# A change to a kernel

A Trainium2 kernel in Tile. Each change is traced through the code before it is run; then its result is given, and at the end why.

## The inputs

From the reference program:

~~~python
D_MODEL = 1024
BATCH = 1
SEQ = 256
DEPTH = 1
CHUNK = 64
N_HEADS_A = 4
HEAD_DIM_A = 64
WIDTH_A = N_HEADS_A * 2 * HEAD_DIM_A
Q_BLOCK = 128
N_HEADS_B = 8
HEAD_DIM_B = 64
WIDTH_B = N_HEADS_B * HEAD_DIM_B
N_PREV_CHUNKS = 8
REL_CLIP = 128
IN_COLS = 3 * WIDTH_A + 3 * WIDTH_B + 2 * D_MODEL
N_EXPERTS = 32
TOP_K = 4
D_FF = 1024
SWIGLU_ALPHA = 1.702
SWIGLU_LIMIT = 7.0
EXPERT_BLOCK = 128
DEEPNORM_ALPHA = (2 * DEPTH) ** 0.25
DEEPNORM_BETA = (8 * DEPTH) ** -0.25
LN_EPS = 1e-5
DEPTH_2 = 2
CONV_DIM = D_MODEL // 2
CONV_WIDTH = 3
HG_HEADS = 4
HG_DK = 128
HG_DV = (D_MODEL // 2) // HG_HEADS
HG_FDIM = HG_HEADS * HG_DK
HG_WIDTH = HG_HEADS * HG_DV
SB_HEADS = 16
SB_HEAD_DIM = D_MODEL // SB_HEADS
SB_WIDTH = SB_HEADS * SB_HEAD_DIM
D_FF_2 = 4 * D_MODEL
N_EVEN = (DEPTH_2 + 1) // 2
N_ODD = DEPTH_2 // 2
AB_IN = 3 * CONV_DIM + 2 * HG_FDIM + 2 * HG_WIDTH
AB_MIX = CONV_DIM + HG_WIDTH
EPS = 1e-6
_drawn_inputs = setup_inputs
def setup_inputs(seed=0):
    out = dict(first_inputs(seed))
    for name, value in second_inputs(seed + 1).items():
        if name != "x":
            out[name + "_2"] = value
    return out
def setup_inputs(seed=0):
    import zlib
    import numpy as np
    out = dict(_drawn_inputs(seed))
    spreads = {}
    factors = {'b_gate': 8.0,
     'lambda_q1': 24.707,
     'lambda_k1': 3.845,
     'lambda_q2': 4.682,
     'lambda_k2': 6.963,
     'subln_w': 5.234,
     'rel_bias': 8.0,
     'w_branch_b': 2.9,
     'b_router': 8.0,
     'b_exp_in': 8.0,
     'b_exp_out': 8.0,
     'norm_mix_2': 4.687,
     'norm_mlp_2': 23.16,
     'hg_norm_2': 64.0,
     'lb_logits_2': 7.597,
     'q_norm_2': 200.0,
     'k_norm_2': 200.0,
     'w_qkv_2': 8.0,
     'w_out_c_2': 8.0}
    for name, (base, spread) in spreads.items():
        noise = np.random.default_rng([zlib.crc32(name.encode()), seed]).standard_normal(out[name].shape)
        drawn = base * np.exp(spread * noise) if base else spread * noise
        out[name] = __import__('jax').numpy.asarray(drawn.astype(out[name].dtype))
    for name, factor in factors.items():
        out[name] = (out[name] * factor).astype(out[name].dtype)
    return out
~~~

## The kernel

This version passes the check below. Parts that the changes do not touch are left out, as marked.

~~~python
import math
from contextlib import ExitStack, contextmanager
import concourse.bass as bass
import concourse.tile as tile
from concourse import mybir
from concourse.bass import ds
from concourse._compat import with_exitstack
F32 = mybir.dt.float32
F32R = mybir.dt.float32r
I32 = mybir.dt.int32
U32 = mybir.dt.uint32
AF = mybir.ActivationFunctionType
ALU = mybir.AluOpType
AX = mybir.AxisListType
ET = mybir.EngineType
D = 1024
NE = 32
CAP = 64
ALPHA = 2.0 ** 0.25
LAM_INIT = 0.8 - 0.6 * math.exp(0.0)
NEG = -1.0e30
class Fill:
    def __init__(self):
        self.q = []
        self.rate = 1.0
        self.due = 0.0
    def add(self, g):
        self.q.append(g)
    def tick(self):
        self.due += self.rate
        while self.due >= 1.0:
            self.due -= 1.0
            self.one()
    def one(self):
        while self.q:
            try:
                next(self.q[0])
                return True
            except StopIteration:
                self.q.pop(0)
        return False
    def drain(self):
        while self.one():
            pass
        self.due = 0.0
class Spare:
    def __init__(self, first, second):
        self.first, self.second = first, second
    def __getitem__(self, key):
        _, r, c = key
        if r == 0:
            return self.first[:, c]
        q = c.start // 1024
        return self.second[q][:, c.start - 1024 * q:c.stop - 1024 * q]
# ... lines 55 to 61 left out
):
    nc = tc.nc
    V, S, G, T = nc.vector, nc.scalar, nc.gpsimd, nc.tensor
    PSUM = bass.MemoryType.PSUM
    const = ctx.enter_context(tc.tile_pool(name="const", bufs=1))
    act = ctx.enter_context(tc.tile_pool(name="act", bufs=1))
    ring = ctx.enter_context(tc.tile_pool(name="ring", bufs=3))
    wsp = ctx.enter_context(tc.tile_pool(name="wsp", bufs=2))
    t2 = ctx.enter_context(tc.tile_pool(name="t2", bufs=8))
    accp = ctx.enter_context(tc.tile_pool(name="accp", bufs=5))
    sm = ctx.enter_context(tc.tile_pool(name="sm", bufs=10))
    pp = ctx.enter_context(tc.tile_pool(name="pp", bufs=4, space=PSUM))
    dram = ctx.enter_context(tc.tile_pool(name="dram", bufs=1, space=bass.MemoryType.DRAM))
    def bank(name="bank", tag="b"):
        return pp.tile([128, 512], F32, tag=tag, name=name)
    def tmp(name, n=512, dt=F32):
        return t2.tile([128, 512], dt, tag="t", name=name)[:, :n]
    def small(name, n=32):
        return sm.tile([128, 64], F32, tag="m", name=name)[:, :n]
    def dump(name, ap):
        if dbg is not None and name in dbg:
            nc.sync.dma_start(dbg[name], ap)
    def bc_rows(src, n):
        return bass.AP(tensor=src.tensor, offset=src.offset, ap=[[0, 128], [1, n]])
    def rows_of(src, n, w=128):
        return bass.AP(tensor=src.tensor, offset=src.offset, ap=[[w, n], [1, w]])
# ... lines 88 to 91 left out
    x_tm = act.tile([128, 2, 1024], F32, name="x_tm")
    h1 = act.tile([128, 2, 1024], F32, name="h1")
    bcs = act.tile([128, 2, 1024], F32, name="bcs")
# ... lines 95 to 98 left out
    ident = const.tile([128, 128], F32, name="ident")
# ... lines 100 to 102 left out
    def wload(src, shape_str, pool=None, parts=1, pin=False, **kw):
        s = (pool or ring).tile([128, 4096], F32, tag="w", name="w")
        n = 1
        for d in src.shape[1:]:
            n *= d
        view = s[:, 0:n].rearrange(shape_str, **kw)
        k = src.shape[1] // parts
        for i in range(parts):
            ins = nc.sync.dma_start(view[:, i * k:(i + 1) * k], src[:, i * k:(i + 1) * k])
            mark["SP"] = ins.ins
            if pin:
                tc.keep_in_program_order(ins)
        return view
    def wcols(w, c0, ncol, k0=0, kc=8, pool=None, parts=1, pin=False):
        return wload(w[k0 * 128:(k0 + kc) * 128, c0:c0 + ncol].rearrange("(k p) n -> p k n", p=128),
                     "p (k n) -> p k n", k=kc, pool=pool, parts=parts, pin=pin)
# ... lines 119 to 123 left out
    raw1, raw2, rb = [accp.tile([128, 512], F32, tag="a", name=n) for n in ("raw1", "raw2", "rb")]
# ... lines 125 to 139 left out
    zero = const.tile([128, 1], F32, name="zero")
    V.memset(zero, 0.0)
    mhalf = const.tile([128, 1], F32, name="mhalf")
    V.memset(mhalf, -0.5)
    def rsqrt(dst, src, eps, scale=1.0):
        n = dst.shape[1]
        v, y, u = small("rsq_v", n), small("rsq_y", n), small("rsq_u", n)
        V.tensor_scalar(v, src, scale, eps, op0=ALU.mult, op1=ALU.add)
        V.tensor_scalar(u.bitcast(I32), v.bitcast(I32), 1, None, op0=ALU.arith_shift_right)
        V.tensor_scalar(y.bitcast(I32), u.bitcast(I32), -1.0, 1597463007.0, op0=ALU.mult, op1=ALU.add)
        for i in range(3):
            V.tensor_tensor(u, y, y, op=ALU.mult)
            V.scalar_tensor_tensor(u, v, -0.5, u, op0=ALU.mult, op1=ALU.mult)
            V.scalar_tensor_tensor(dst if i == 2 else y, u, 1.5, y, op0=ALU.add, op1=ALU.mult)
    def rsqrt_g(dst, src, eps, scale=1.0):
        n = dst.shape[1]
        v = small("rsq_v", n)
        V.tensor_scalar(v, src, scale, eps, op0=ALU.mult, op1=ALU.add)
        mark["G"] = G.tensor_tensor(dst, v, mhalf.to_broadcast([128, n]), op=ALU.pow).ins
    def stats(src, t, mv, name):
        st = small(name + "st", 12).rearrange("p (a k) -> p a k", a=2)
        for a in range(2):
            V.bn_stats(st[:, a, :], src[:, a * 512:(a + 1) * 512])
        return V.bn_aggr(mv[:, t, :], st).ins
    def split(hi, lo, src):
        mark["S"] = S.copy(hi, src).ins
        mark["V"] = V.tensor_tensor(lo, src, hi.bitcast(F32), op=ALU.subtract).ins
        return mark["V"]
    def two(a, c):
        return a[:, c:c + 2, :].rearrange("p a t -> p (a t)")
    def fm(src, evac, name, c0=0, n=8, tag="b"):
        for c in range(c0, c0 + n, 2):
            p = bank(name, tag)
            for t in range(2):
                for cc in range(2):
                    T.transpose(p[:, cc * 256 + t * 128:cc * 256 + (t + 1) * 128], src(t, c + cc), ident)
            last = evac(c, p)
            if c == c0:
                mark["first"] = last
        return last
    def evac_affine(xh, xl, g, b, keep=None):
        def f(c, p):
            v = tmp("aff") if keep is None else two(keep, c)
            S.activation(v[:, 0:256], p[:, 0:256], AF.Identity, bias=b[:, c:c + 1], scale=g[:, c:c + 1])
            V.tensor_scalar(v[:, 256:512], p[:, 256:512], g[:, c + 1:c + 2], b[:, c + 1:c + 2],
                            op0=ALU.mult, op1=ALU.add)
            if xh is not None:
                return split(two(xh, c), two(xl, c), v)
        return f
    hold, ready, deferred = [], [], []
    def wsplit(ws, k, n0):
        if ready:
            return ready.pop(0)
        wh = wsp.tile([128, 2, 512], F32R, tag="wh", name="wh")
        wl = wsp.tile([128, 2, 512], F32R, tag="wl", name="wl")
        with ExitStack() as held:
            for ins in hold.pop(0) if hold else ():
                held.enter_context(tc.issue_after(ins))
            split(wh, wl, ws[:, k:k + 2, n0:n0 + 512])
        return wh, wl
    def gemm_a(xh, xl, wk, outs, first=True, last=True):
        n = len(wk)
        for i in range(0, n, 2):
            ws, k, n0, _ = wk[i]
# ... lines 204 to 233 left out
    def whole(ws, n0=0, ks=range(8)):
        return [(ws, k, n0, k) for k in ks]
    def gemm_wide(ah, al, tiles, outs, side=iter(()), done=lambda n, t: None, cut=False):
        for i, (ws, c) in enumerate(tiles):
            if i == len(tiles) - 1:
                gemm_tail(ah, al, ws, c, outs, first=i == 0, done=done, cut=cut)
                return
            for n in range(2):
                gemm_a(ah, al, [(ws, k, 512 * n, c + k) for k in range(4)], outs[n], first=i == 0, last=False)
            next(side, None)
            fill.drain()
    def pieces(n, t, split=True):
        return [slice(0, 256), slice(256, 512)] if split and n == 1 and t == 1 else [slice(0, 512)]
# ... lines 247 to 266 left out
    def banks(name):
        return [bank(name, "g") for _ in range(2)]
    st1 = ExitStack()
    st2 = ExitStack()
    ring2 = st2.enter_context(tc.tile_pool(name="ring2", bufs=4, reuse_waits="tile"))
    ring3 = st2.enter_context(tc.tile_pool(name="ring3", bufs=1, reuse_waits="tile"))
    p1 = st1.enter_context(tc.tile_pool(name="p1", bufs=1))
    bias_b0 = p1.tile([128, 5, 256], F32, name="bias")
    xhl = ring2.tile([128, 2, 8, 256], F32R, tag="w", name="xhl")
    ohl = ring2.tile([128, 2, 2, 4, 256], F32R, tag="w", name="ohl")
    qk = ring2.tile([128, 4096], F32, tag="w", name="qk")
    vab = ring2.tile([128, 4096], F32, tag="w", name="vab")
    wa_t1 = ring3.tile([128, 2, 4, 512], F32, tag="w", name="wa")
# ... lines 280 to 282 left out
    def bias_b(h):
        return bias_b0[:, h] if h < 5 else bias_b1[:, h - 5]
# ... lines 285 to 296 left out
    vT0 = const.tile([128, 16], F32, name="vT0")
# ... lines 298 to 303 left out
    def spread(*srcs, eng=nc.sync):
        for i, v in enumerate(srcs):
            n = 2048 // len(srcs)
            eng.dma_start(bflat[:, i * n:(i + 1) * n], bc_rows(v, n))
    slot_i = const.tile([128, 64], F32, name="slot_i")
    G.iota(slot_i, pattern=[[1, 64]], base=0, channel_multiplier=0, allow_small_or_imprecise_dtypes=True)
    def qk_block(ws, i):
        o = banks("qkp")
        end = gemm_b(xh, xl, ws, 0, o)
        for m in range(2):
            dst = two(qkT[:, i], 2 * m)
            if i % 2 == 0:
                moved = S.activation(dst, o[m], AF.Copy, scale=0.125)
            else:
                moved = S.copy(dst, o[m])
        return end, moved.ins
    def v_block(ws, dst):
        o = banks("vp")
        gemm_a(xh, xl, whole(ws), o)
        for t in range(2):
            S.copy(dst[:, t], o[t])
# ... lines 325 to 327 left out
    with tc.issue_after(first_end):
        vT = const.tile([128, 128], F32, name="vT")
# ... lines 330 to 332 left out
        abT = const.tile([128, 96], F32, name="abT")
# ... lines 334 to 337 left out
    with tc.issue_after(after_v):
# ... lines 339 to 341 left out
        extd = dram.tile([8, 384], F32, name="extd")
# ... lines 343 to 347 left out
    with tc.issue_after(after_v), tc.issue_after(after_s):
        u_lt = const.tile([128, 128], F32, name="u_lt")
        V.tensor_scalar(u_lt, jp[:, 0:128], 0.0, None, op0=ALU.is_gt)
        ones = const.tile([128, 128], F32, name="ones")
# ... lines 352 to 356 left out
    with tc.issue_after(after_v), tc.issue_after(first_move):
        lam = const.tile([128, 1], F32, name="lam")
# ... lines 359 to 364 left out
        sub8 = const.tile([128, 1], F32, name="sub8")
        V.tensor_scalar(sub8, vT[:, 100:101], 1.0 - LAM_INIT, None, op0=ALU.mult)
    rtoe = h1.rearrange("p t n -> p (t n)").rearrange("p (h k) -> p h k", h=8)
    def softmax_pair(s, ps, bias_aps, nk, l, slope=1.0):
        for c in range(2):
            V.scalar_tensor_tensor(s[:, c, :nk], bias_aps[c], slope, ps[c][:, :nk], op0=ALU.mult, op1=ALU.add)
        m = small("smx", 2)
        V.tensor_reduce(m, s[:, :, :nk], axis=AX.X, op=ALU.max)
        nm_ = small("nm", 2)
        V.tensor_scalar(nm_, m, -1.0, None, op0=ALU.mult)
        for c in range(2):
            S.activation(s[:, c, :nk], s[:, c, :nk], AF.Exp, bias=nm_[:, c:c + 1], accum_out=l[:, c:c + 1])
    def scores(a, h, t):
        nk = 128 * (t + 1)
        ps = []
        for c in range(2):
            p = bank("sc")
            T.matmul(p[:, :nk], qkT[64 * c:64 * c + 64, a, h, t * 128:(t + 1) * 128],
                     qkT[64 * c:64 * c + 64, a + 1, h, 0:nk], start=True, stop=True)
            ps.append(p)
        return nk, ps
    def chain_a():
        ss = [small("ss", 4) for _ in range(2)]
        units = [(t, h) for t in range(2) for h in range(4)]
        held = {}
# ... lines 390 to 402 left out
        def second(u):
            t, h = u
            s = held.pop(u)
            p = bank("aT")
            for kt in range(t + 1):
                T.transpose(p[:, kt * 128:(kt + 1) * 128], s[:, 0, kt * 128:(kt + 1) * 128], ident)
            aT = tmp("aT", 256)
            S.copy(aT[:, :128 * (t + 1)], p[:, :128 * (t + 1)])
            held[u] = s, aT
        def third(u):
            t, h = u
            s, aT = held.pop(u)
            o = bank("oa")
            for kt in range(t + 1):
                T.matmul(o[:, 0:128], aT[:, kt * 128:(kt + 1) * 128], vA[:, kt, h * 128:(h + 1) * 128],
                         start=kt == 0, stop=kt == t)
            V.tensor_copy(oA[:, t, h * 128:(h + 1) * 128], o[:, 0:128])
            S.activation(s[:, 1, 0:128], o[:, 0:128], AF.Square, accum_out=ss[t][:, h:h + 1])
        def fin(t):
            r4 = small("r4", 4)
            rsqrt(r4, ss[t], 1e-5, 1.0 / 128.0)
            o3 = oA[:, t].rearrange("p (h d) -> p h d", h=4)
            V.tensor_tensor(o3, o3, r4[:, :, None].to_broadcast([128, 4, 128]), op=ALU.mult)
            p = bank("oaT")
            for h in range(4):
                T.transpose(p[:, h * 128:(h + 1) * 128], oA[:, t, h * 128:(h + 1) * 128], ident)
            v = tmp("oaS")
            V.tensor_scalar(v, p, sub8, None, op0=ALU.mult)
            split(ohl[:, 0, 0, :, t * 128:(t + 1) * 128], ohl[:, 0, 1, :, t * 128:(t + 1) * 128],
                  v.rearrange("p (h q) -> p h q", h=4))
        for i in range(len(units) + 2):
            if i < len(units):
                first(units[i])
                yield
            if 0 < i <= len(units):
                second(units[i - 1])
            if i > 1:
# ... lines 440 to 446 left out
    def chain_b():
        pT, held = {}, {}
        def first(j, t):
            nk, ps = scores(2, j, t)
            s = tmp("sB").rearrange("p (c k) -> p c k", c=2)
            l, r = small("l", 2), small("r", 2)
            softmax_pair(s, ps, [bias_b(2 * j + c)[:, 256 - nk:256] for c in range(2)], nk, l)
            V.reciprocal(r, l)
            for c in range(2):
                V.tensor_scalar(s[:, c, :nk], s[:, c, :nk], r[:, c:c + 1], None, op0=ALU.mult)
            held[j, t] = s
# ... lines 458 to 470 left out
        def third(j, t):
            if t:
                o = bank("ob")
                for c in range(2):
                    h = 2 * j + c
                    T.matmul(o[64 * c:64 * c + 64, 0:256], vB[:, 0, h * 64:(h + 1) * 64], pT[j][c][:, 0, :],
                             start=True, stop=False)
                    T.matmul(o[64 * c:64 * c + 64, 128:256], vB[:, 1, h * 64:(h + 1) * 64], pT[j][c][:, 1, 128:256],
                             start=False, stop=True)
                split(ohl[:, 1, 0, j, :], ohl[:, 1, 1, j, :], o[:, 0:256])
        units = [(j, t) for j in range(4) for t in range(2)]
        for i in range(len(units) + 2):
            if i < len(units):
                first(*units[i])
                yield
            if 0 < i <= len(units):
                second(*units[i - 1])
            if i > 1:
                third(*units[i - 2])
            yield
    silu_c = const.tile([128, 8], F32, name="silu_c")
    modT = [const.tile([128, 48], F32, name=f"modT{l}") for l in range(2)]
    scl = [const.tile([128, 2, 8], F32, name=f"scl{l}") for l in range(2)]
    def ada_pool(pool, kp=4):
        return [lambda i: pool.tile([128, kp, 512], F32, tag="wa", name="wa"), True, kp]
    ada_ring = [lambda i: wa_t1[:, i], True, 4]
    pending = []
    def ada(items, late=True):
# ... lines 499 to 511 left out
        def flush(h):
            if h[1] // 2 in (2, 5):
                pending.append(h)
            else:
                finish(*h)
        def load(l, j, i, pin=False):
            w = ada_ring[0](i)
            r = 128 * ada_ring[2]
            ins = nc.gpsimd.dma_start(w, ada_w_2[l, r * i:r * (i + 1), 512 * j:512 * (j + 1)]
                                      .rearrange("(k p) n -> p k n", p=128))
            if pin:
                tc.keep_in_program_order(ins)
            return w
        held, got = [], None
        for n, (l, j, tag) in enumerate(items):
            if len(held) > 2:
                flush(held.pop(0))
            if late and n == len(items) - 1:
                while held:
                    flush(held.pop(0))
                yield
            if got is None:
                got = [load(l, j, i, True) for i in range(2)]
                yield
            kp = ada_ring[2]
            acc = accp.tile([128, 512], F32, tag="a", name="adacc")
            nxt = []
            for i in range(8 // kp):
                g_ = got[i]
                G.tensor_tensor(g_, g_, silu_c[:, kp * i:kp * i + kp, None].to_broadcast([128, kp, 512]), op=ALU.mult)
                if kp == 4:
# ... lines 543 to 548 left out
                if i + 2 < 8 // kp:
                    got.append(load(l, j, i + 2))
                elif ada_ring[1] and n + 1 < len(items):
                    nxt.append(load(*items[n + 1][0:2], i + 2 - 8 // kp))
            got = nxt or None
            held.append((l, j, acc, tag))
            yield
# ... lines 556 to 558 left out
    def finish_rows(last=False):
        if last:
            late_rows.extend(gate_row(*h) for h in drain(iter(())))
        while late_rows:
            late_rows.pop(0)()
    def gate_cols(j):
        return gate[:, j // 6, 512 * (j % 2):512 * (j % 2) + 512]
    def gate_row(l, j, acc, tag):
        p = bank("ada", tag)
        g = gate_cols(j)
        keep(T.matmul(p, ones, acc, start=True, stop=True))
        return lambda: V.tensor_tensor(g, g, p, op=ALU.add)
    def drain_into(side):
        for _ in side:
            pass
    def drain(side):
        drain_into(side)
        taken = list(pending)
        pending.clear()
        return taken
# ... lines 579 to 603 left out
    rr = const.tile([128, 2, 32], F32, name="rr")
    gw = const.tile([128, 2, 32], F32, name="gw")
    cnt = const.tile([128, 32], F32, name="cnt")
    wr = const.tile([128, 8, 32], F32, name="wr")
    brt = const.tile([128, 32], F32, name="brt")
# ... lines 609 to 646 left out
    def evac_plain(c, p):
        split(two(xh, c), two(xl, c), p)
    fm(lambda t, c: mg[:, t, c * 128:(c + 1) * 128], evac_plain, "mT")
    wo = [wcols(w_out[0], 0, 1024, k0=4 * i, kc=4, pool=ring, pin=True) for i in range(2)]
    spread(ln1_g, ln1_b)
    o = [banks("wo") for _ in range(2)]
    def join(n, t):
        V.scalar_tensor_tensor(x_tm[:, t, 512 * n:512 * (n + 1)], x_tm[:, t, 512 * n:512 * (n + 1)], ALPHA, o[n][t],
                               op0=ALU.mult, op1=ALU.add)
# ... lines 656 to 658 left out
    i8 = const.tile([128, 2, 8], U32, name="i8")
    f8 = small("f8", 16).rearrange("p (t k) -> p t k", t=2)
    Mr = const.tile([128, 2, 32], F32R, name="M")
    M = Mr.bitcast(F32)
# ... lines 663 to 665 left out
    V.tensor_copy(onr, ones)
    bi = accp.tile([128, 512], F32, tag="a", name="bi")
    keep(nc.sync.dma_start(bi, b_exp_in[0].rearrange("e (q n) -> (e q) n", q=4)))
    first_acc = [(bank("pg", "g"), bank("pu", "g")) for _ in range(2)]
    def expert_bias(p, oh, q, pin=lambda i: i, halves=(0, 1)):
        for hv in halves:
            pin(T.matmul(p[64 * hv:64 * hv + 64, :], oh[:, q + hv:q + hv + 1].to_broadcast([128, 64]), bi,
                         start=True, stop=False))
    def first_bias(e, i, halves=(0, 1)):
        expert_bias(first_acc[e][i], ident[:, 4 * e:4 * e + 4], 2 * i, keep, halves)
    pl = bank("lg")
    h1T = [tmp("h1T") for _ in range(4)]
    mv = small("ln1mv", 4).rearrange("p (t k) -> p t k", t=2)
    rs = small("ln1r", 2)
    for t in range(2):
        stats(x_tm[:, t], t, mv, "ln1")
        rsqrt_g(rs[:, t:t + 1], mv[:, t, 1:2], 1e-5)
        normed = V.tensor_scalar(x_tm[:, t], x_tm[:, t], mv[:, t, 0:1], rs[:, t:t + 1], op0=ALU.subtract, op1=ALU.mult).ins
    first_bias(0, 0)
    for t in range(2):
        for hf in range(2):
            p = bank("h1T")
            for c in range(4):
                keep(T.transpose(p[:, c * 128:(c + 1) * 128], x_tm[:, t, (4 * hf + c) * 128:(4 * hf + c + 1) * 128],
                                 ident))
            if hf:
                S.copy(h1T[2 * t + 1], p)
            else:
                V.tensor_copy(h1T[2 * t], p)
        if t == 0:
            with tc.issue_after(normed):
                V.tensor_tensor(h1[:, 0], x_tm[:, 0], bcs[:, 0], op=ALU.mult)
        for k in range(8):
            keep(T.matmul(pl[:, 32 * t:32 * t + 32], h1T[2 * t + k // 4][:, (k % 4) * 128:(k % 4 + 1) * 128], wr[:, k, :], start=k == 0,
                          stop=k == 7, skip_group_check=True))
        V.tensor_tensor(lg[:, t], pl[:, 32 * t:32 * t + 32], brt, op=ALU.add)
        V.max(m8[:, t], lg[:, t])
        V.max_index(i8[:, t], m8[:, t], lg[:, t])
        V.tensor_copy(f8[:, t], i8[:, t])
        V.tensor_scalar(Mr[:, t], slot_i[:, 0:32], f8[:, t, 0:1], None, op0=ALU.is_equal)
        for j in range(1, 4):
            V.scalar_tensor_tensor(Mr[:, t], slot_i[:, 0:32], f8[:, t, j:j + 1], M[:, t],
                                   op0=ALU.is_equal, op1=ALU.add)
    with tc.issue_after(mark["G"]):
        G.tensor_tensor(h1[:, 1], x_tm[:, 1], bcs[:, 0], op=ALU.mult)
        for t in (1, 0):
            G.tensor_tensor(h1[:, t], h1[:, t], bcs[:, 1], op=ALU.add)
    dump("h1", h1)
    dump("lg", lg)
    first_bias(0, 1)
    first_bias(1, 0)
    pr = bank("rank")
    keep(T.matmul(pr[:, 0:64], ur, Mr.rearrange("p t e -> p (t e)"), start=True, stop=False, skip_group_check=True))
    keep(T.matmul(pr[:, 32:64], onr, Mr[:, 0], start=False, stop=False, skip_group_check=True))
    keep(T.matmul(pr[:, 64:96], onr, Mr[:, 0], start=False, stop=False, skip_group_check=True))
    keep(T.matmul(pr[:, 64:96], onr, Mr[:, 1], start=False, stop=True, skip_group_check=True))
    V.scalar_tensor_tensor(rr, pr[:, 0:64].rearrange("p (t e) -> p t e", t=2), 1.0, M, op0=ALU.add, op1=ALU.mult)
    V.tensor_scalar(rr, rr, -1.0, None, op0=ALU.add)
    first_bias(1, 1)
    V.tensor_copy(cnt, pr[:, 64:96])
    st1.close()
    bo = []
    def load_bo():
        for n in range(2):
            bo.append(accp.tile([128, 512], F32, tag="a", name="bo")[0:32])
            nc.gpsimd.dma_start(bo[n], b_exp_out[0, :, 512 * n:512 * (n + 1)])
    n_tile = [0]
    def w_exp(e, only2=False):
        wi = w_exp_in[0, e] if isinstance(e, int) else w_exp_in[0, ds(e, 1)].rearrange("o k n -> (o k) n")
        wo_ = w_exp_out[0, e] if isinstance(e, int) else w_exp_out[0, ds(e, 1)].rearrange("o k n -> (o k) n")
        def pick():
            if only2:
                return ring2
            m = n_tile[0]
            n_tile[0] += 1
            return (ring2, ring, ring2, ring2, ring, ring3, ring, ring2)[m % 8] if m < 119 else (
                ring, ring, ring, ring2, ring2, ring3, ring2, ring2)[(m + 1) % 8]
        def tin(i):
            return wload(wi[i * 256:(i + 1) * 256, :].rearrange("(p r) n -> p r n", r=2), "p (r n) -> p r n", r=2,
                         pool=pick(), pin=not only2 and n_tile[0] <= 8,
                         parts=2 if isinstance(e, int) and e == n_exp - 1 and i > 1 else 1)
        def tout(i):
            return wload(wo_[i * 512:(i + 1) * 512, :].rearrange("(p r) n -> p r n", r=4), "p (r n) -> p r n", r=4,
                         pool=pick(), pin=not only2 and n_tile[0] <= 8,
                         parts=4 if isinstance(e, int) and e == n_exp - 1 and i == 1 else 1)
        def spare():
            src = wi[512:768, :].rearrange("(p r) n -> p r n", r=2)
            a = x_tm.rearrange("p t n -> p (t n)")
            b = [wsp.tile([128, 1024], F32, tag="wl", name="ws") for _ in range(2)]
            keep(nc.sync.dma_start(a, src[:, 0]))
            for q in range(2):
                keep(nc.sync.dma_start(b[q], src[:, 1, 1024 * q:1024 * (q + 1)]))
            return Spare(a, b)
        if isinstance(e, int) and e == 1:
            return [lambda: tin(0), lambda: tin(1), spare, lambda: tin(3)] + [lambda i=i: tout(i) for i in range(2)]
        return [lambda i=i: tin(i) for i in range(4)] + [lambda i=i: tout(i) for i in range(2)]
    def w_all(ld):
        w = [f() for f in ld]
        return w[0:4], w[4:6]
    def gather(rank_aps, pin=lambda i: i):
        n = len(rank_aps)
        xg = wsp.tile([128, 8, 128], F32, tag="wh", name="xg")
        sel = tmp("sel", 256).rearrange("p (t s) -> p t s", t=2)
        for t in range(2):
            for a in range(n):
                mark["sel"] = V.tensor_scalar(sel[:, t, a * 64:(a + 1) * 64], slot_i, rank_aps[a][:, t:t + 1], None,
                                              op0=ALU.is_equal).ins
        w = 64 * n
        for hf in range(2):
            p = bank("xg")
            for kc in range(4):
                i, r = divmod(4 * hf + kc, 2)
                for t in range(2):
                    pin(T.matmul(p[:, kc * 128:kc * 128 + w], h1[:, t, 256 * i + r:256 * (i + 1):2], sel[:, t, 0:w],
                                 start=t == 0, stop=t == 1))
            S.copy(xg[:, 4 * hf:4 * hf + 4, 0:w], p.rearrange("p (k s) -> p k s", k=4)[:, :, 0:w])
        return xg
    def expert(xg, a, rank_ap, gate_ap, oh, tin, tout, mid=None, acc=None, sums=None):
        sd = tmp("sd", 256).rearrange("p (t s) -> p t s", t=2)
        for t in range(2):
            for d_ in range(2):
                V.tensor_scalar(sd[:, t, d_ * 64:(d_ + 1) * 64], slot_i, rank_ap[:, t:t + 1], gate_ap[:, t:t + 1],
                                op0=ALU.is_equal, op1=ALU.mult)
        p2_ = bank("sT")
        for t in range(2):
            T.transpose(p2_[:, t * 128:(t + 1) * 128], sd[:, t], ident)
        sT = tmp("sTs", 256)
        S.copy(sT, p2_[:, 0:256])
        pg_, pu_ = acc or (bank("pg", "g"), bank("pu", "g"))
        if acc is None:
            expert_bias(pg_, oh, 0)
            expert_bias(pu_, oh, 2)
        for i in range(4):
            for r in range(2):
                xs_ = xg[:, 2 * i + r, a * 64:(a + 1) * 64]
                z = i == 3 and r == 1
                for p, b0 in ((pg_, 0), (pu_, 1024)):
                    for hv in range(2):
                        up = T.matmul(p[64 * hv:64 * hv + 64, :], xs_,
                                      tin[i][:, r, b0 + hv * 512:b0 + (hv + 1) * 512], start=False, stop=z)
                if i == 0 and r == 1:
                    mark["up"] = up.ins
        last = up.ins
        if mid:
            mid()
        if sums is not None:
            with tc.issue_after(last):
                for t in range(2):
                    for j in range(2):
                        p = bank("pc", "bg"[t])
                        T.matmul(p, ident, facc[:, t, j * 512:(j + 1) * 512], start=True, stop=False)
                        sums[t, j] = p
# ... lines 818 to 830 left out
        py = bank("py")
# ... lines 832 to 863 left out
    def facc_init():
        next(ada0, None)
        with tc.issue_after(first_sel):
            for t in range(2):
                V.tensor_scalar(facc[:, t], h1[:, t], ALPHA, None, op0=ALU.mult)
    def ln2_rows():
        for i, v in enumerate((ln2_g, ln2_b)):
            for n in range(2):
                row = tmp("row")[0:1]
                nc.gpsimd.dma_start(row, rows_of(v[512 * n:512 * (n + 1)], 1, 512) if len(v.shape) == 1 else rows_of(v[0:1, 512 * n:512 * (n + 1)], 1, 512))
                p = bank("row")
                T.matmul(p, ones[0:1, :], row, start=True, stop=True)
                S.copy(x_tm[:, i, 512 * n:512 * (n + 1)], p)
    def out_bias():
        pg = bank("gT")
        for t in range(2):
            T.transpose(pg[0:32, t * 128:(t + 1) * 128], gw[:, t], ident)
        gT = tmp("gTs", 256)
        V.tensor_copy(gT[0:32], pg[0:32, 0:256])
        for t in range(2):
            for n in range(2):
                p = bank("fi")
                T.matmul(p, gT[0:32, t * 128:(t + 1) * 128], bo[n], start=True, stop=True)
                f = facc[:, t, n * 512:(n + 1) * 512]
                V.tensor_tensor(f, f, p, op=ALU.add)
    tab = const.tile([128, 2, 16], F32, name="tab")
    ti = const.tile([128, 20], I32, name="ti")
    row_f = const.tile([128, 1], F32, name="row_f")
    lbl = const.tile([128, 2, 4], F32, name="lbl")
    late = ctx.enter_context(tc.tile_pool(name="late", bufs=1, side="right"))
    u_gt = late.tile([128, 128], F32R, name="u_gt")
    zmask = late.tile([128, 128], F32R, name="zmask")
    st_m = ExitStack()
    masks = st_m.enter_context(tc.tile_pool(name="mask", bufs=1, side="right")).tile([128, 5, 128], I32, name="masks")
    def later_consts():
        G.iota(row_f, pattern=[[1, 1]], base=0, channel_multiplier=1, allow_small_or_imprecise_dtypes=True)
        nb = small("nb", 32)
        V.tensor_scalar(nb, cnt, float(CAP), None, op0=ALU.is_gt)
        for m in (2, 3):
            V.scalar_tensor_tensor(nb, cnt, float(m * CAP), nb, op0=ALU.is_gt, op1=ALU.add)
        cum = small("cum", 32)
        V.tensor_tensor_scan(cum, ones[:, 0:32], nb, 0.0, op0=ALU.mult, op1=ALU.add)
        pre = small("pre", 32)
        V.tensor_tensor(pre, cum, nb, op=ALU.subtract)
        ia = tmp("ia").rearrange("p (j e) -> p j e", j=16)
        ib = tmp("ib").rearrange("p (j e) -> p j e", j=16)
        jb = slot_i[:, 0:16, None].to_broadcast([128, 16, 32])
        V.tensor_tensor(ia, jb, pre[:, None, :].to_broadcast([128, 16, 32]), op=ALU.is_ge)
        V.tensor_tensor(ib, jb, cum[:, None, :].to_broadcast([128, 16, 32]), op=ALU.is_lt)
        V.tensor_tensor(ia, ia, ib, op=ALU.mult)
        V.tensor_tensor(ib, ia, slot_i[:, None, 0:32].to_broadcast([128, 16, 32]), op=ALU.mult)
        V.tensor_reduce(tab[:, 0], ib, axis=AX.X, op=ALU.add)
        V.tensor_tensor(ib, ia, pre[:, None, :].to_broadcast([128, 16, 32]), op=ALU.mult)
        V.tensor_reduce(tab[:, 1], ib, axis=AX.X, op=ALU.add)
        V.tensor_tensor(tab[:, 1], slot_i[:, 0:16], tab[:, 1], op=ALU.subtract)
        V.tensor_scalar(tab[:, 1], tab[:, 1], 1.0, float(CAP), op0=ALU.add, op1=ALU.mult)
        V.tensor_copy(ti[:, 0:16], tab[:, 0])
        V.tensor_copy(ti[:, 16:17], cum[:, 31:32])
        jp2 = tmp("jp2", 128, I32)
        G.iota(jp2, pattern=[[1, 128]], base=0, channel_multiplier=-1)
        V.tensor_scalar(u_gt, jp2, 0.0, None, op0=ALU.is_lt)
        V.tensor_scalar(zmask, jp2, 0.0, NEG, op0=ALU.is_le, op1=ALU.mult)
        col = tmp("col", 128, I32)
        G.iota(col, pattern=[[1, 128]], base=0, channel_multiplier=0)
        row_i = small("row_i", 1).bitcast(I32)
        G.iota(row_i, pattern=[[1, 1]], base=0, channel_multiplier=1)
        for i, sh in enumerate((4, 3, 2, 1, 0)):
            ci, ri = tmp("ci", 128, I32), small("ri", 1).bitcast(I32)
            V.tensor_scalar(ci, col, sh, None, op0=ALU.arith_shift_right)
            V.tensor_scalar(ri, row_i, sh, None, op0=ALU.arith_shift_right)
            rf = small("rf", 1)
            V.tensor_copy(rf, ri)
            V.tensor_scalar(masks[:, i, :], ci, rf, None, op0=ALU.is_equal)
        for i in range(4):
            V.tensor_tensor(masks[:, i, :], masks[:, i, :], masks[:, i + 1, :], op=ALU.subtract)
            V.tensor_tensor(masks[:, i, :], masks[:, i, :], u_lt, op=ALU.mult)
        lb = small("lb", 12).rearrange("p (a c) -> p a c", a=3)
        lmx = small("lmx", 4)
        lt = vT[:, 88:100].rearrange("p (a c) -> p a c", a=3)
        V.tensor_tensor(lmx, lt[:, 0], lt[:, 1], op=ALU.max)
        V.tensor_tensor(lmx, lmx, lt[:, 2], op=ALU.max)
        V.tensor_tensor(lb, lt, lmx[:, None, :].to_broadcast([128, 3, 4]), op=ALU.subtract)
        S.activation(lb, lb, AF.Exp)
        lsum = small("lsum", 4)
        V.tensor_tensor(lsum, lb[:, 0], lb[:, 1], op=ALU.add)
        V.tensor_tensor(lsum, lsum, lb[:, 2], op=ALU.add)
        V.reciprocal(lsum, lsum)
        V.tensor_tensor(lbl[:, 0], lb[:, 0], lsum, op=ALU.mult)
        V.tensor_scalar(lbl[:, 1], lbl[:, 0], -1.0, 1.0, op0=ALU.mult, op1=ALU.add)
    sums, xg1 = {}, []
    def after_first():
        with tc.issue_after(mark["up"]):
            xg1.append(gather([rr[:, :, 1]]))
        facc_init()
    def pairs_of(e0, e1, xg, got=None):
        for e in range(e0, e1, 2):
            nxt = None
            for a in range(2):
                ee = e + a
                ld = w_exp(ee)
                if got is not None:
                    w = got + [f() for f in ld[3:]]
                    got = None
                    tin, tout = w[0:4], w[4:6]
                else:
                    tin, tout = w_all(ld)
                if ee == 1:
                    xg = xg1.pop()
                expert(xg, a if e else 0, rr[:, :, ee], gw[:, :, ee], ident[:, 4 * ee:4 * ee + 4], tin, tout,
                       {0: after_first, 2: load_bo, 4: ln2_rows, 6: out_bias}.get(ee), first_acc[ee] if ee < 2 else None,
                       sums if ee == n_exp - 1 else None)
                if a == 0 and e + 2 < n_exp:
                    with tc.issue_after(mark["up"]):
                        nxt = gather([rr[:, :, e + 2 + b] for b in range(2)])
            xg = nxt
            if e == 0:
                later_consts()
        return xg
    xg = pairs_of(0, 20, xg)
    got = [f() for f in w_exp(20)[0:3]]
    with tc.issue_after(mark["SP"]):
        n_over = nc.values_load(ti[0:1, 16:17], min_val=0, max_val=15)
    with tc.For_i(0, n_over, 1) as it:
        eo = nc.values_load(ti[0:1, ds(it, 1)], engines=(ET.SP,), min_val=0, max_val=NE - 1)
        cur = small("cur", 2)
        V.tensor_copy(cur, tab[:, :, ds(it, 1)].rearrange("p a o -> p (a o)"))
        oh = small("oh", 32)
        V.tensor_scalar(oh, slot_i[:, 0:32], cur[:, 0:1], None, op0=ALU.is_equal)
        e4, ohc = small("e4", 4), small("ohc", 4)
        V.tensor_scalar(e4[:, 0:1], cur[:, 0:1], 4.0, None, op0=ALU.mult)
        V.tensor_scalar(e4, slot_i[:, 0:4], e4[:, 0:1], None, op0=ALU.add)
        V.tensor_scalar(ohc, e4, row_f, None, op0=ALU.is_equal)
        sel2 = small("sel2", 64).rearrange("p (t e) -> p t e", t=2)
        rk, gk = small("rk", 2), small("gk", 2)
        for src, dst in ((rr, rk), (gw, gk)):
            V.tensor_tensor(sel2, src, oh[:, None, :].to_broadcast([128, 2, 32]), op=ALU.mult)
            V.tensor_reduce(dst, sel2, axis=AX.X, op=ALU.add)
        V.tensor_scalar(rk, rk, cur[:, 1:2], None, op0=ALU.subtract)
        xo = gather([rk])
        tin, tout = w_all(w_exp(eo, only2=True))
        expert(xo, 0, rk, gk, ohc, tin, tout)
    pairs_of(20, n_exp, xg, got)
    w_ahead = [wcols(w_in_ab_2[0], 2048, 512), wcols(w_in_ab_2[0], 1536, 512), wcols(w_in_ab_2[0], 2560, 512)]
    dump("facc", facc)
    st2.close()
    xr = facc
    st3 = ExitStack()
    p3 = st3.enter_context(tc.tile_pool(name="p3", bufs=1, reuse_waits="tile"))
    xhl = p3.tile([128, 2, 8, 256], F32R, name="xhl3")
    xh, xl = xhl[:, 0], xhl[:, 1]
    def norm_fm(l, i, ws, side, tag="b", rtag="g", order=((0, 0), (0, 1), (1, 0), (1, 1)),
                early=False):
        ss = small("nss", 6).rearrange("p (t n) -> p t n", t=2)
        rs, v = small("nrs", 2), small("nv", 2)
        ps = [bank("nT", tag) for _ in range(4)]
        pb, rb = bank("rb", rtag), tmp("rb", 256)
        sp = [[wsp.tile([128, 2, 512], F32R, tag=w, name=w) for w in ("wh", "wl")] for _ in range(2)]
        ready.extend(sp)
        gates = drain(iter(()))
        rows = []
        if early:
            for q in range(2):
                keep(S.copy(sp[q][0], ws[:, 2 * q:2 * q + 2, 0:512]))
            rows.append(gate_row(*gates.pop(0)))
        for n, t in order:
            if (n, t) == order[2] and not early:
                keep(S.copy(sp[0][0], ws[:, 0:2, 0:512]))
            for cs in pieces(n, t, not early):
                cols = slice(n * 512 + cs.start, n * 512 + cs.stop)
                q = n + (cs.start > 0)
                keep(S.activation(h1[:, t, cols], xr[:, t, cols], AF.Square, scale=1.0 / 32.0,
                                  accum_out=ss[:, t, q:q + 1]))
        if not early:
            keep(S.copy(sp[1][0], ws[:, 2:4, 0:512]))
        for n, t in order:
            for c in range(4 * n, 4 * n + 4):
                keep(T.transpose(ps[c // 2][:, (c % 2) * 256 + t * 128:(c % 2) * 256 + (t + 1) * 128],
                                 xr[:, t, c * 128:(c + 1) * 128], ident))
        for t in range(2):
            nv = V.scalar_tensor_tensor(v[:, t:t + 1], ss[:, t, 0:1], 1e-6, ss[:, t, 1:2], op0=ALU.add, op1=ALU.add)
            if t == 1 and not early:
                nv = V.tensor_tensor(v[:, t:t + 1], v[:, t:t + 1], ss[:, t, 2:3], op=ALU.add)
            last = G.tensor_tensor(rs[:, t:t + 1], v[:, t:t + 1], mhalf, op=ALU.pow)
            half = slice(128 * t, 128 * (t + 1))
            keep(T.matmul(pb[:, half], rs[:, t:t + 1].to_broadcast([128, 128]), ident, start=t == 0, stop=t == 1,
                          skip_group_check=True))
        S.copy(rb, pb[:, 0:256])
        for g in gates:
            rows.append(gate_row(*g))
        with tc.issue_after(nv.ins):
            V.tensor_tensor(sp[0][1], ws[:, 0:2, 0:512], sp[0][0].bitcast(F32), op=ALU.subtract)
        with tc.issue_after(last.ins):
            last = G.tensor_tensor(sp[1][1], ws[:, 2:4, 0:512], sp[1][0].bitcast(F32), op=ALU.subtract)
        with tc.issue_after(last.ins):
            for l_, i_ in {(0, 0): ((0, 0), (0, 1)), (0, 1): ((1, 0),), (1, 0): ((1, 1),)}.get((l, i), ()):
# ... lines 1059 to 1061 left out
        def col(a, c):
            return a[:, c:c + 1]
# ... lines 1064 to 1072 left out
    def resid(o, t, n, i, store=False):
        for cs in pieces(n, t):
            cols = slice(512 * n + cs.start, 512 * n + cs.stop)
            y = tmp("res")[:, 0:cs.stop - cs.start]
            V.tensor_tensor(y, o[:, cs], gate[:, i, cols], op=ALU.mult)
            xa = xr[:, t, cols]
            mark["x"] = V.tensor_tensor(xa, xa, y, op=ALU.add).ins
            if store:
                nc.sync.dma_start(out[0, t * 128:(t + 1) * 128, cols], xa)
    def mlp(l, last, w_first, items, then=lambda side: None):
        with tc.tile_pool(name="pm", bufs=2, reuse_waits="tile") as pm, tc.tile_pool(name="ram", bufs=2, reuse_waits="tile") as ram:
            ada_ring[:] = ada_pool(ram)
            acc = [[bank("acc") for _ in range(2)] for _ in range(2)]
            def up(f):
# ... lines 1087 to 1091 left out
                hh = pm.tile([128, 2, 4, 256], F32R, tag="hh", name="hh")
# ... lines 1093 to 1114 left out
    p4 = st.enter_context(tc.tile_pool(name="p4", bufs=1, reuse_waits="tile"))
    hq, hk, hb, hE, hM = [p4.tile([128, 4, 256], F32, name=f"fq{i}") for i in range(5)]
    yhl = p4.tile([128, 2, 8, 256], F32R, name="yhl")
    yh, yl = yhl[:, 0], yhl[:, 1]
    vv, sg_ = h1[:, 0].rearrange("p (t n) -> p t n", t=2), h1[:, 1].rearrange("p (t n) -> p t n", t=2)
    AT = p4.tile([128, 2, 4, 128], F32, name="AT")
    A01 = p4.tile([128, 4, 128], F32, name="A01")
    uu = p4.tile([128, 4, 258], F32, name="uu")
    cvs = [p4.tile([128, 512], F32, name=f"cv{m}") for m in range(2)]
    mv = small("ln2mv", 4).rearrange("p (t k) -> p t k", t=2)
    rs = small("ln2r", 2)
    def centre(t):
        for n in range(2):
            cols = slice(512 * n, 512 * (n + 1))
            V.scalar_tensor_tensor(xr[:, t, cols], sums[t, n], mv[:, t, 0:1], x_tm[:, 0, cols], op0=ALU.subtract,
                                   op1=ALU.mult)
# ... lines 1131 to 1144 left out
    ada_ring[:] = ada_pool(st.enter_context(tc.tile_pool(name="ra4", bufs=2, reuse_waits="tile")))
# ... lines 1146 to 1167 left out
    def flat(a):
        return a.rearrange("p h t -> p (h t)")
    def pairs(t, lhs, rhs):
        p = bank("lv")
        for h in range(4):
            T.matmul(p[:, h * 128:(h + 1) * 128], lhs[:, h, t * 128:(t + 1) * 128],
                     rhs[:, h, t * 128:(t + 1) * 128], start=True, stop=True)
        return p.rearrange("p (h t) -> p h t", h=4)
    def upper(a, sz):
        return a.rearrange("p (n s) -> p n s", s=sz)[:, :, sz // 2:]
# ... lines 1178 to 1254 left out
    def hg_cols(c0, name, w=None, wide=False):
        w = wcols(w_in_ab_2[0], c0, 512) if w is None else w
        o = banks(name)
        if wide:
            gemm_a(xh, xl, whole(w), o)
        else:
            gemm_b(xh, xl, w, 0, o)
        return o
# ... lines 1263 to 1297 left out
    def proj_out(l, ah, al, w, order, side):
        tiles = [(wcols(w, 0, 1024, k0=4 * i, kc=4), 4 * i) for i in order]
        o = [banks("po") for _ in range(2)]
        gemm_wide(ah, al, tiles, o, side, lambda n, t: resid(o[n][t], t, n, 0), cut=True)
        dump(f"xm{l}", xr)
        w_first = wcols(mlp_w1_2[l], 0, 512)
        norm_fm(l, 1, w_first, side)
        return w_first
    def second_norm(side):
        dump("x_l0", xr)
        w = [wcols(w_qkv_2[0], 1024 * i, 512) for i in range(2)]
        norm_fm(1, 0, w[0], side, "g", "b")
        return w
# ... lines 1311 to 1315 left out
    p5 = st.enter_context(tc.tile_pool(name="p5", bufs=1, reuse_waits="tile"))
    vv = h1
    qk5 = p5.tile([128, 2, 2, 512], F32, name="qk5")
    qkT5 = p5.tile([128, 2, 8, 256], F32, name="qkT5")
    ohl5 = p5.tile([128, 2, 8, 256], F32R, name="ohl5")
    io = st_m.enter_context(tc.tile_pool(name="io", bufs=1, side="right")).tile([128, 2, 128], F32R, name="io")
# ... lines 1322 to 1324 left out
    zp = st.enter_context(tc.tile_pool(name="zp", bufs=2, reuse_waits="tile"))
    ada_ring[:] = ada_pool(st.enter_context(tc.tile_pool(name="ra5", bufs=2)), 2)
    ada1 = ada([(1, j, "g" if j > 9 else "b") for j in (7, 8, 9, 10, 11)])
    next(ada1, None)
    def qk_half(i, hf):
        wq = wcols(w_qkv_2[0], 1024 * i + 512 * hf, 512) if hf else w_first[i]
        o = banks("qk5")
        gemm_a(xh, xl, whole(wq), o)
        finish_rows(i == 0 and hf == 1)
        def evac():
            for t in range(2):
                S.copy(qk5[:, i, t], o[t])
                sq = tmp("sq")
                S.activation(sq, o[t], AF.Square)
                V.tensor_reduce(ss5[hf][:, i, t], sq.rearrange("p (h d) -> p h d", h=8), axis=AX.X, op=ALU.add)
        deferred.append(evac)
    def v_half(hf):
        wv = wcols(w_qkv_2[0], 2048 + 512 * hf, 512)
        o = banks("v5")
        gemm_a(xh, xl, whole(wv), o)
        for t in range(2):
            S.copy(vv[:, t, 512 * hf:512 * (hf + 1)], o[t])
    ss5 = [small("ss5", 32).rearrange("p (i t h) -> p i t h", i=2, t=2) for _ in range(2)]
    def chain_s(hf):
# ... lines 1349 to 1360 left out
            def ev(c, p, i=i):
                V.tensor_scalar(two(qkT5[:, i], 4 * hf + c), p, vT[:, 101 + i:102 + i],
                                0.125 if i == 0 else 1.0, op0=ALU.mult, op1=ALU.mult)
            fm(lambda t, c, i=i: qk5[:, i, t, c * 128:(c + 1) * 128], ev, "qkT5", n=4)
            yield
        held = {}
        def first(c):
            Z = zp.tile([128, 2, 384], F32, tag="Z", name="Z")
            E = zp.tile([128, 2, 384], F32, tag="E", name="E")
            L = zp.tile([128, 2, 384], F32, tag="L", name="L")
# ... lines 1371 to 1387 left out
            Lh, Ll = [zp.tile([128, 2, 384], F32R, tag=n[0], name=n) for n in ("Eh", "Ll")]
            split(Lh, Ll, L)
            held[c] = Z, (Lh, Ll)
        def second(c):
            Z, Ls = held[c]
            p0, p1 = [bank("pl").rearrange("p (a k) -> p a k", a=2) for _ in range(2)]
            p1 = p1[:, :, 0:128]
            for i, l in enumerate(Ls):
                T.matmul(p0, u_gt, l[:, :, 0:256], start=i == 0, stop=False, skip_group_check=True)
                T.matmul(p0[:, :, 128:256], ones_r, l[:, :, 256:384], start=False, stop=i == 1, skip_group_check=True)
                T.matmul(p1, u_gt, l[:, :, 256:384], start=i == 0, stop=i == 1, skip_group_check=True)
            V.tensor_tensor(Z[:, :, 0:256], Z[:, :, 0:256], p0, op=ALU.subtract)
            V.tensor_tensor(Z[:, :, 256:384], Z[:, :, 256:384], p1, op=ALU.subtract)
            S.activation(Z, Z, AF.Exp)
        def third(c):
            Z, _ = held.pop(c)
            po = bank("po5")
            for a in range(2):
                h = 2 * c + a
                T.matmul(po[64 * a:64 * a + 64, 0:256], vv[:, 0, h * 64:(h + 1) * 64], Z[:, a, 0:256],
                         start=True, stop=False)
                T.matmul(po[64 * a:64 * a + 64, 128:256], vv[:, 1, h * 64:(h + 1) * 64], Z[:, a, 256:384],
                         start=False, stop=True)
            split(ohl5[:, 0, c], ohl5[:, 1, c], po[:, 0:256])
# ... lines 1412 to 1441 left out
_INS = ['x', 'ln_in_g', 'ln_in_b', 'w_in', 'b_gate', 'lambda_q1', 'lambda_k1', 'lambda_q2', 'lambda_k2',
# ... lines 1443 to 1446 left out
_OUTS = [((1, 256, 1024), 'float32')]
def kernel(**inputs):
# ... lines 1449 to 1455 left out
    for name in _INS:
        a = _np.ascontiguousarray(inputs[name])
        arrays[f"in_{name}_dram"] = a
        args.append(nc.dram_tensor(f"in_{name}_dram", a.shape, _mybir.dt.from_np(a.dtype), kind="ExternalInput").ap())
    for i, (shape, dtype) in enumerate(_OUTS):
        dt = _mybir.dt.from_np(_np.dtype(dtype))
        args.append(nc.dram_tensor(f"out_{i}_dram", shape, dt, kind="ExternalOutput").ap())
# ... lines 1463 to 1467 left out
~~~

## The check

Each version is built for the chip and then run in the instruction-level simulator with its race detector on. The run must end, and the outputs must be finite and agree with the reference within bounds. A version can fail by a data race, a semaphore race, a deadlock, NaN or inf, wrong values, a read of memory that it has not written, or a refusal by the build. The simulator fills memory that was never written with NaN and refuses most reads of bytes that still belong to an earlier tile. Tile gives a tile its slot at its first write; tiles of one tag take their slots in the order in which the code first writes them, while other ready work may be reordered; a deadlock over slots is found when the kernel is built.

## Change 1, to the kernel above

~~~diff
--- before.py
+++ after.py
@@ -738,8 +738,9 @@
                 return ring2
             m = n_tile[0]
             n_tile[0] += 1
-            return (ring2, ring, ring2, ring2, ring, ring3, ring, ring2)[m % 8] if m < 119 else (
-                ring, ring, ring, ring2, ring2, ring3, ring2, ring2)[(m + 1) % 8]
+            return {"1": ring, "2": ring2, "3": ring3}[
+                "21221312" [m % 8] if m < 88 else "21321212"[m % 8] if m < 96 else
+                "21321221"[m % 8] if m < 104 else "11322221"[m % 8]]
         def tin(i):
             return wload(wi[i * 256:(i + 1) * 256, :].rearrange("(p r) n -> p r n", r=2), "p (r n) -> p r n", r=2,
                          pool=pick(), pin=not only2 and n_tile[0] <= 8,
@@ -962,7 +963,7 @@
                 ee = e + a
                 ld = w_exp(ee)
                 if got is not None:
-                    w = got + [f() for f in ld[3:]]
+                    w = got + [f() for f in ld[len(got):]]
                     got = None
                     tin, tout = w[0:4], w[4:6]
                 else:
@@ -980,7 +981,7 @@
                 later_consts()
         return xg
     xg = pairs_of(0, 20, xg)
-    got = [f() for f in w_exp(20)[0:3]]
+    got = [f() for f in w_exp(20)[0:4]]
     with tc.issue_after(mark["SP"]):
         n_over = nc.values_load(ti[0:1, 16:17], min_val=0, max_val=15)
     with tc.For_i(0, n_over, 1) as it:
~~~

### Trace

1. Hunks in order.
   - Hunk 1, `pick()`: the mapping from tile number m to `ring` (3 slots), `ring2` (4) or `ring3` (1) becomes string tables with bounds 88, 96 and 104. All tiles stay [128, 4096] F32, tag "w".
   - Hunk 2, `pairs_of`: `ld[3:]` becomes `ld[len(got):]`.
   - Hunk 3: before the overflow loop, `w_exp(20)[0:4]` is loaded instead of `[0:3]`.

2. Numbering m. `w_exp` returns 4 `tin` and 2 `tout` lambdas, and each calls `pick()` when run. Expert 0 takes m=0..5. Expert 1 uses `spare` for one tile, so it takes 6..10. Expert e≥2 starts at 11+6(e-2)=6e-1. So expert 14 starts at 83, expert 17 at 101, expert 20 at 119, and expert 31 at 185, ending at 190.

3. Does the early part change, where `pin` and the leftovers in `ring2` matter? "21221312" reads ring2, ring, ring2, ring2, ring, ring3, ring, ring2, which is the old tuple item for item. Up to m=87 nothing differs, so the pinned loads m=0..7 and the handover from `xhl`, `ohl`, `qk` and `vab` are as before.

4. Does any table ask a pool for more than it holds? Each table has three 1s, four 2s and one 3. At the seams the sequences are:
   - ring: 81, 84, 86, 89, 92, 94, 97, 100, 103, 104, 105, 111, 112, 113, 119, 120, 121.
   - ring2: 80, 82, 83, 87, 88, 91, 93, 95, 96, 99, 101, 102, 107, 108, 109, 110, 115..118.
   - ring3: 85, 90, 98, 106, 114, 122.

5. Can a reuse wait close a cycle? The shortest distances are:
   - 90 waits for 85. 85 is `tin(2)` of expert 14 (83..88), and 90 is `tin(1)` of expert 15, a whole expert later in use.
   - 105 waits for 100. 100 is `tout(1)` of expert 16 (95..100), and 105 is `tout(0)` of expert 17. Expert 16's down matmuls need no expert 17 weight.
   - 102 waits for 95, and 104 waits for 97; both holders belong to expert 16.

   Part of the down projection is left out. Even if `tout(0)` is freed only once `tout(1)` is used, those two are neighbours and the distance is at least 5. Every holder is an earlier tile whose users need only tiles loaded before the waiter, so the SP queue advances.

6. What do the four prefetched tiles hold across the loop? m=119: 119%8=7, "11322221"[7] is "1". m=120 gives index 0, "1". m=121 gives index 1, "1". m=122 gives index 2, "3". They are ring, ring, ring, ring3. The loop calls `w_exp(eo, only2=True)`, which returns `ring2` and leaves `n_tile` alone. A prefetch in `ring2` would have cost the loop a slot across its whole body; none lands there.

7. Can the prefetches get slots before the loop? 119, 120 and 121 wait for 111, 112 (expert 18) and 113 (`tin(0)` of expert 19). 122 waits for 114, `tin(1)` of expert 19. All are consumed by `pairs_of(0, 20, xg)`, traced earlier. The loop's `ring2` tiles follow 115..118, also expert 19's. The body still puts 6 tiles through 4 slots, as before: `tout` waits for `tin(0)` and `tin(1)`, which the up matmuls release.

8. `mark["SP"]` is now the DMA of m=122. `issue_after` holds only SP's part of `values_load` behind it. That DMA waits on PE work of expert 19, which precedes PE's own loop entry. No loop instruction is needed to free m=114, so there is no cycle.

9. Are the weights paired correctly afterwards? `got` holds `tin(0)`..`tin(3)`. In `pairs_of(20, n_exp, xg, got)`, `len(got)` is 4, so `ld[4:]` is `tout(0)`, `tout(1)`. The list comprehension is evaluated before `got = None`. `w[0:4]` and `w[4:6]` are then right. Leaving `[3:]` would have shifted `tout`; the second hunk prevents it.

10. After the loop: m=123, 124 use ring2 (`tout` of expert 20); 125, 126 ring2; 127, 128, 129 ring; 130 ring3. 127 waits for 119, and 130 for 122, both read by expert 20 first. 129 waits for 121, also expert 20's. A middle period repeats with distances 6 to 8.

11. The end: the last `ring` users are 183, 184 (`tout` of expert 30) and 185 (`tin(0)` of expert 31). The three `w_ahead` tiles take those slots after their matmuls. `st2.close()` still comes after every ring2/ring3 use, and `p3` has `reuse_waits="tile"`. No pool changes size, so SBUF use is unchanged.

12. The riskiest new access is the fourth prefetch held over the overflow loop. It is closed by "11322221"[122 % 8] being ring3, while the loop draws on `ring2` only. Arithmetic and operand order are the same. The forecast is a pass, with small residual doubt over scheduling of slots in unseen lines.

Verdict before the run: it passes the check (chance of passing: 93 in 100).

### Result

The version passed the check.

## Why change 1 passed

A near version deadlocked:

~~~text
DeadlockException: Deadlock detected!
Tile w_4860 (needed by I-4797, BassTileLoopBlock from kernel.py::986) is waiting for a slot of tag 'w' (without tag= or offset=, a tile's tag is its name) of pool 'ring2' (bufs=4); only 2 of that tag's slots are held (by w_4779, w_4781), but this control-flow block can't start until as many are free as its body uses.
Tile w_5092 (needed by I-5093, InstDMACopy from kernel.py::111) is waiting for a slot of tag 'w' (without tag= or offset=, a tile's tag is its name) of pool 'ring' (bufs=3); all of that tag's slots are held by w_4773, w_4775, w_4777.
[cut]
~~~

From that version to this one:

~~~diff
--- before.py
+++ after.py
@@ -739,6 +739,7 @@
             m = n_tile[0]
             n_tile[0] += 1
-            return (ring2, ring, ring2, ring2, ring, ring3, ring, ring2)[m % 8] if m < 119 else (
-                ring, ring, ring, ring2, ring2, ring3, ring2, ring2)[(m + 1) % 8]
+            return {"1": ring, "2": ring2, "3": ring3}[
+                "21221312" [m % 8] if m < 88 else "21321212"[m % 8] if m < 96 else
+                "21321221"[m % 8] if m < 104 else "11322221"[m % 8]]
         def tin(i):
             return wload(wi[i * 256:(i + 1) * 256, :].rearrange("(p r) n -> p r n", r=2), "p (r n) -> p r n", r=2,
@@ -981,5 +982,5 @@
         return xg
     xg = pairs_of(0, 20, xg)
-    got = [f() for f in w_exp(20)[0:5]]
+    got = [f() for f in w_exp(20)[0:4]]
     with tc.issue_after(mark["SP"]):
         n_over = nc.values_load(ti[0:1, 16:17], min_val=0, max_val=15)
~~~

The riskiest point is the prefetch held across the overflow loop. The loop calls `w_all(w_exp(eo, only2=True))`, six tiles that all come from `ring2` with `bufs=4`. Its body therefore needs all four slots. Tiles prefetched for expert 20 are m=119 to 122. With `"11322221"[m % 8]` they go to `ring`, `ring`, `ring` and `ring3`, so none sits in `ring2`.

The near version kept the old table and `w_exp(20)[0:5]`. Its indices (m+1)%8 for m=119 to 123 are 0 to 4: three in `ring`, two in `ring2`. That fits the message: `w_4779`, `w_4781` hold `ring2`, and `w_4773`, `w_4775`, `w_4777` hold `ring`. The prefetched tiles are read only by `pairs_of(20, n_exp, xg, got)` after the loop, while the block "can't start until as many are free as its body uses". The wait on `ring` for `w_5092` is likely a later expert's load behind the same stop.

Both differing places matter. By the rule in the message, the old table with `[0:4]` still puts m=122 in `ring2`, and the new table with `[0:5]` puts m=123 there; neither was run. `ld[len(got):]` then leaves exactly `tout(0)` and `tout(1)`. The rule comes from the message, the placement from the code.

On a chip. No chip run of this version is shown, and a pass in the simulator leaves that open.

The trace in hindsight. The forecast was right, and step 6 decided it. That step understates the penalty: "would have cost the loop a slot across its whole body"; in fact one held `ring2` slot of four stops the block from starting. Step 5 says 90 is "a whole expert later in use"; the distance from 85 is 5 tiles, one short of an expert's six. Step 10 says "distances 6 to 8"; in the steady table each pool's tile count equals its slots, so each distance is exactly 8, as 127-119 and 130-122 show. Steps 5 and 7 leaned on left-out lines of `expert` for when `tout` slots are freed; the pass settles that doubt for the build.

To carry over. When loads are prefetched ahead of a Tile loop and consumed after it, compute each prefetched tile's pool from the selection table and check that the loop's pool still has as many free slots as the body uses.
